# A change to a kernel

A Trainium2 kernel in raw Bass. Each change is traced through the code before it is run; then its result is given, and at the end why.

## The inputs

From the reference program:

~~~python
D_MODEL = 1024
BATCH = 1
SEQ = 512
DEPTH = 2
HEAD_DIM = 64
N_A_LAYERS = DEPTH // 2
N_B_LAYERS = DEPTH - N_A_LAYERS
FOX_HEADS = D_MODEL // HEAD_DIM
SWA_Q_HEADS = D_MODEL // HEAD_DIM
SWA_KV_HEADS = SWA_Q_HEADS // 8
SWA_GROUP = SWA_Q_HEADS // SWA_KV_HEADS
WINDOW = 128
Q_BLOCK = 128
D_FF = 4 * D_MODEL
N_BUCKETS = 32
REL_MAX_DIST = 128
NORM_EPS = 1e-6
kernel_name = "yoco_fox_swa_sink_hybrid"
_drawn_inputs = setup_inputs
def setup_inputs(seed: int = 0) -> dict:
    key = jax.random.key(seed)
    ks = jax.random.split(key, 20)
    f32 = jnp.float32
    hw = FOX_HEADS * HEAD_DIM
    qw = SWA_Q_HEADS * HEAD_DIM
    kvw = SWA_KV_HEADS * HEAD_DIM
    def nrm(k, shape, fan_in):
        return jax.random.normal(k, shape, f32) * (fan_in ** -0.5)
    def gain(k, shape):
        return 1.0 + 0.05 * jax.random.normal(k, shape, f32)
    return {
        "x": jax.random.normal(ks[0], (BATCH, SEQ, D_MODEL), f32),
        "g_attn": gain(ks[1], (DEPTH, D_MODEL)),
        "g_mlp": gain(ks[2], (DEPTH, D_MODEL)),
        "w_in_a": nrm(ks[3], (N_A_LAYERS, D_MODEL, 3 * hw + FOX_HEADS), D_MODEL),
        "b_f": 3.0 + 0.5 * jax.random.normal(ks[4], (N_A_LAYERS, FOX_HEADS), f32),
        "gq_a": gain(ks[5], (N_A_LAYERS, HEAD_DIM)),
        "gk_a": gain(ks[6], (N_A_LAYERS, HEAD_DIM)),
        "w_out_a": nrm(ks[7], (N_A_LAYERS, hw, D_MODEL), hw),
        "g_kv": gain(ks[8], (D_MODEL,)),
        "w_kv": nrm(ks[9], (D_MODEL, 2 * kvw), D_MODEL),
        "gk_b": gain(ks[10], (HEAD_DIM,)),
        "w_q_b": nrm(ks[11], (N_B_LAYERS, D_MODEL, qw), D_MODEL),
        "gq_b": gain(ks[12], (N_B_LAYERS, HEAD_DIM)),
        "sinks": 0.5 * jax.random.normal(ks[13], (N_B_LAYERS, SWA_Q_HEADS), f32),
        "rel_bias": 0.2 * jax.random.normal(ks[14], (N_BUCKETS, SWA_Q_HEADS), f32),
        "w_out_b": nrm(ks[15], (N_B_LAYERS, qw, D_MODEL), qw),
        "w_up": nrm(ks[16], (DEPTH, D_MODEL, D_FF), D_MODEL),
        "w_down": nrm(ks[17], (DEPTH, D_FF, D_MODEL), D_FF),
    }
def setup_inputs(seed=0):
    import zlib
    import numpy as np
    out = dict(_drawn_inputs(seed))
    spreads = {}
    factors = {'gq_a': 3.57,
     'gk_a': 3.5,
     'g_kv': 5.081,
     'gk_b': 8.0,
     'gq_b': 8.0,
     'sinks': 64.0,
     'rel_bias': 3.375}
    for name, (base, spread) in spreads.items():
        noise = np.random.default_rng([zlib.crc32(name.encode()), seed]).standard_normal(out[name].shape)
        drawn = base * np.exp(spread * noise) if base else spread * noise
        out[name] = __import__('jax').numpy.asarray(drawn.astype(out[name].dtype))
    for name, factor in factors.items():
        out[name] = (out[name] * factor).astype(out[name].dtype)
    return out
~~~

## The kernel

This version passes the check below. Parts that the changes do not touch are left out, as marked.

~~~python
from contextlib import ExitStack
import numpy as np
import concourse.bass as bass
from concourse import mybir
ALU = mybir.AluOpType
ACT = mybir.ActivationFunctionType
F32 = mybir.dt.float32
F32R = mybir.dt.float32r
AX_X = mybir.AxisListType.X
P = 128
D = 1024
T = 512
HD = 64
HEADS = 16
PAIRS = HEADS // 2
# ... lines 16 to 24 left out
UNIT = 2048
U_V = 0
U_PAIR = 4
# ... lines 28 to 30 left out
U_KV = 48
U_Q = 49
N_UNITS = 89
FILL_V, FILL_ATTN0, FILL_OUT_A, FILL_MLP0, FILL_KV, FILL_Q, FILL_OUT_B, FILL_MLP1 = range(8)
GAIN = {FILL_V: 0, FILL_ATTN0: 0, FILL_Q: 1, FILL_MLP0: 2, FILL_MLP1: 3, FILL_KV: 4}
# ... lines 36 to 60 left out
def build(nc, x, g_attn, g_mlp, w_in_a, b_f, gq_a, gk_a, w_out_a, g_kv, w_kv, gk_b,
          w_q_b, gq_b, sinks, rel_bias, w_out_b, w_up, w_down, consts, out):
    with ExitStack() as ctx:
# ... lines 64 to 80 left out
        stage = sb("stage", [P, 2, UNIT])
        w_hi = sb("w_hi", [P, 2, UNIT], F32R)
        w_lo = sb("w_lo", [P, 2, UNIT], F32R)
# ... lines 84 to 119 left out
        v_all = at("v_all", [P, PAIRS, TB, P], F32, area)
# ... lines 121 to 160 left out
        w_hi_ready = sem("w_hi_ready")
        w_lo_ready = sem("w_lo_ready")
# ... lines 163 to 234 left out
        swa_scores_done = sem("swa_scores_done")
        swa_sinks_done = sem("swa_sinks_done")
        swa_sinks_ready = sem("swa_sinks_ready")
        swa_probs_ready = sem("swa_probs_ready")
        swa_out_done = sem("swa_out_done")
        swa_den_ready = sem("swa_den_ready")
        swa_recip_step = sem("swa_recip_step")
        swa_recip_refined = sem("swa_recip_refined")
        swa_v_ready = sem("swa_v_ready")
        swa_out_stored = sem("swa_out_stored")
        u_ready = sem("u_ready")
        r_made = sem("r_made")
        r_hi_ready = sem("r_hi_ready")
        r_lo_ready = sem("r_lo_ready")
        fin_ready = sem("fin_ready")
        fin_turned = sem("fin_turned")
        out_copied = sem("out_copied")
        out_stored = [sem("out_stored0"), sem("out_stored1")]
        def after(eng, s, count):
            if not (isinstance(count, int) and count <= 0):
                eng.wait_ge(s, count)
        SCORE_BANKS = ((2, 3, 4), (5, 6, 7))
        V_BANKS = (0, 2, 4, 0)
        Q_BANKS = (0, 4, 0, 0, 0, 0, 0, 0)
        block = ctx.enter_context(nc.Block())
# ... lines 260 to 266 stand in the diff
                sp.dma_start(dst, src).then_inc(landed[s], 16)
            sp.dma_start(kept[:], consts[:, 0:C_TEMP]).then_inc(consts_landed, 16)
            w_in = w_in_a[0].rearrange("(k p) n -> p k n", p=P)
            for v in range(4):
                if v == 2:
                    sp.dma_start(ctemp[:], consts[:, C_TEMP:C_ALL]).then_inc(ctemp_landed, 16)
                load(U_V + v, (U_V + v) % 2, w_in[:, :, 2 * D + 256 * v:2 * D + 256 * v + 256], k=KC)
                if v == 0:
                    for b in range(TB):
                        sp.dma_start(x_in[:, b, :], x[0, b * P:(b + 1) * P, :]).then_inc(x_landed[b], 16)
                if v == 1:
                    sp.dma_start(rel[0:N_BUCKETS, :], rel_bias).then_inc(small_landed, 16)
                    sp.dma_start(sinkb[:], sinks[0].partition_broadcast(P)).then_inc(small_landed, 16)
                    sp.dma_start(g_in2[0:16, :], g_mlp.rearrange("l (k p) -> (l k) p", p=P)).then_inc(small_landed, 16)
                    sp.dma_start(g_in2[16:24, :], g_kv.rearrange("(k p) -> k p", p=P)).then_inc(small_landed, 16)
                    for n, g in enumerate((gq_a[0], gk_a[0], gq_b[0], gk_b)):
                        sp.dma_start(g_in2[24 + n:25 + n, :].rearrange("o (t d) -> o t d", t=2),
                                     g[None, None, :].to_broadcast([1, 2, HD])).then_inc(small_landed, 16)
                    sp.wait_ge(wf_zero, 2)
                    sp.dma_start(bf[0:HEADS, :], b_f[0].rearrange("(h o) -> h o", o=1)).then_inc(wf_landed, 16)
                    sp.dma_start(wf[:, :, 0:HEADS], w_in[:, :, 3 * D:3 * D + HEADS]).then_inc(wf_landed, 16)
            def load_pair(i, s):
                slot_free(U_PAIR + i)
                dst = stage[:, s, :].rearrange("p (t k n) -> p t k n", t=2, k=KC)
                for t in range(2):
                    sp.dma_start(dst[:, t], w_in[:, :, bass.ds(i * P + t * D, P)]).then_inc(landed[s], 16)
            with sp.Fori(0, PAIRS // 2) as i:
                for j in range(2):
                    load_pair(2 * i + j, (U_PAIR + j) % 2)
            def load_out(which, w):
                src = w.rearrange("(k p) n -> p k n", p=P)
                with sp.Fori(0, 2) as i:
# ... lines 299 to 301 left out
            def load_mlp(d):
                layer, half = d // 2, d % 2
                up = w_up[layer].rearrange("(k p) n -> p k n", p=P)
                with sp.Fori(0, 4) as i:
# ... lines 306 to 309 left out
                with sp.Fori(0, 4) as i:
                    for j in range(2):
                        u = U_DOWN[d] + j
                        load(u + 2 * i, u % 2, down[:, :, bass.ds(i * 256 + 128 * j, P)], k=FH)
            load_out(0, w_out_a[0])
            load_mlp(0)
            sp.wait_ge(xn_ready, KC * (FILL_OUT_A + 1))
            sp.wait_ge(bias_row_stored, 16)
            hank_src = bass.AP(ext.tensor, 0, [[1, P], [384, HEADS], [1, 2 * WINDOW]])
            sp.dma_start(hank[:], hank_src).then_inc(hank_landed, 16)
            load_mlp(1)
            load(U_KV, U_KV % 2, w_kv.rearrange("(k p) n -> p k n", p=P), k=KC)
            wq = w_q_b[0].rearrange("(k p) n -> p k n", p=P)
            for v in range(4):
                load(U_Q + v, (U_Q + v) % 2, wq[:, :, 256 * v:256 * v + 256], k=KC)
            load_out(1, w_out_b[0])
            load_mlp(2)
            load_mlp(3)
            dst = out[0].rearrange("(b p) n -> p b n", p=P)
            for n in range(KC):
                sp.wait_ge(out_copied, n + 1)
                sp.dma_start(dst[:, :, n * P:(n + 1) * P], out_sb[:, n % 2]).then_inc(out_stored[n % 2], 16)
            for s in range(2):
                sp.wait_ge(out_stored[s], 16 * KC // 2)
        @block.gpsimd
        def _(pool):
# ... lines 336 to 352 stand in the diff
                fox_squares(i, 0)
# ... lines 354 to 364 stand in the diff
            pool.wait_ge(hankel_hi_ready, 1)
            for half in range(2):
                heads = slice(half * HEADS // 2, (half + 1) * HEADS // 2)
                nc.gpsimd.tensor_tensor(hk_lo[:, heads, :], hank[:, heads, :], hk_hi[:, heads, :].bitcast(F32),
                                        ALU.subtract).then_inc(hankel_lo_ready, 1)
                if half == 0:
                    low(U_Q + 2, (U_Q + 2) % 2)
            for j in range(PAIRS - 2):
                low_squares(swa_sq_lo, swa_sq_hi, 0, swa_squared, j + 4, swa_squares_split)
                if j % 2 == 1:
                    u = U_Q + 3 + j // 2
                    low(u, u % 2)
# ... lines 377 to 383 stand in the diff
        @block.scalar
        def _(act):
# ... lines 386 to 392 stand in the diff
                act.wait_ge(h_written, h_base + c + 1)
                after(act, norm_accumulated, 9 * q + c if not (q == 0 and isinstance(c, int) and c < 2) else 0)
                src = hT[:, bass.ds(c, 1), :].rearrange("p a n -> p (a n)")
                nc.scalar.activation(sqt[:, slot, :], src, ACT.Square).then_inc(norm_squared, 1)
            def norm_rstd(q):
                act.wait_ge(norm_summed, q + 1)
                nc.scalar.activation(rst[:, 0, :], ps[:, 7, :], ACT.Ln, bias=EPS).then_inc(norm_ln_step, 1)
                act.wait_ge(norm_ln_step, 2 * q + 1)
                nc.scalar.activation(rst[:, 0, :], rst[:, 0, :], ACT.Exp, scale=-0.5).then_inc(norm_ln_step, 1)
                act.wait_ge(norm_ln_step, 2 * q + 2)
                nc.scalar.activation(sqt[:, 0, :], rst[:, 0, :], ACT.Square).then_inc(norm_rstd_ready, 1)
            def fill_hi():
                for c in range(KC):
                    act.wait_ge(xhat_ready, c + 1)
                    if c < KC - 1:
                        act.wait_ge(v_chunk_used, c + 1)
                    else:
                        act.wait_ge(w_used, U_V + 4)
                    nc.scalar.activation(xn_hi[:, c, :], x_hat[:, c, :], ACT.Identity,
                                         scale=gains[:, c:c + 1]).then_inc(xn_hi_ready, 1)
            def h_hi(fill, h_base, c):
                act.wait_ge(h_written, h_base + c + 1)
                src = hT[:, bass.ds(c, 1), :].rearrange("p a n -> p (a n)")
                dst = xn_hi[:, bass.ds(c, 1), :].rearrange("p a n -> p (a n)")
                nc.scalar.activation(dst, src, ACT.Identity,
                                     scale=gains[:, bass.ds(8 * GAIN[fill] + c, 1)]).then_inc(xn_hi_ready, 1)
            split(1, 0, 0)
            act.wait_ge(constants_ready, 1)
            for c in range(KC):
                h_hi(FILL_V, 0, c)
                if 2 <= c < 6:
# ... lines 424 to 430 stand in the diff
                norm_square(0, 0, c, c % 2)
                if c == 3:
                    split(2, 2, 0)
            norm_rstd(0)
            split(2, 3, 1)
            act.wait_ge(bias_row_ready, 1)
            act.dma_start(ext, ext_sb[:]).then_inc(bias_row_stored, 16)
            split(2 + 2, 4, 0)
            fill_hi()
            split(2 + 2, 5, 1)
            act.wait_ge(gate_projected, 1)
            act.wait_ge(bias_row_stored, 16)
            nc.scalar.activation(ct[:, 0, :], ps[:, 6, :], ACT.Identity, bias=bf[:, 0:1]).then_inc(gate_scalar_step, 1)
            act.wait_ge(gate_scalar_step, 1)
            nc.scalar.activation(ct[:, 1, :], ct[:, 0, :], ACT.Abs).then_inc(gate_scalar_step, 1)
            act.wait_ge(gate_scalar_step, 2)
            nc.scalar.activation(ct[:, 1, :], ct[:, 1, :], ACT.Exp, scale=-1.0).then_inc(gate_scalar_step, 1)
            act.wait_ge(gate_scalar_step, 3)
            nc.scalar.activation(ct[:, 1, :], ct[:, 1, :], ACT.Ln, bias=1.0).then_inc(gate_scalar_step, 1)
            def fox_square(i, t):
                if t == 0:
                    act.wait_ge(fox_q_projected, i + 1)
                else:
                    act.wait_ge(w_used, U_PAIR + i + 1)
                after(act, fox_normed, 2 * i - 1 + t)
                nc.scalar.activation(raw[:, t, :], ps[:, t, :], ACT.Copy)
                ins = nc.scalar.activation(sqt[:, t, :], ps[:, t, :], ACT.Square)
                if not (isinstance(i, int) and i == 0):
                    after(act, fox_summed, 2 * i + t)
                    ins = nc.scalar.activation(fox_sq_hi[:], ps[:, t, :], ACT.Square)
                ins.then_inc(fox_squared, 1)
            def fox_rstd(i, t):
# ... lines 463 to 465 left out
                nc.scalar.activation(rst[:, t, :], rst[:, t, :], ACT.Exp, scale=-0.5).then_inc(fox_ln_step, 1)
                act.wait_ge(fox_ln_step, 4 * i + 2 * t + 2)
                nc.scalar.activation(sqt[:, t, :], rst[:, t, :], ACT.Square).then_inc(fox_rstd_ready, 1)
            def fox_hi(i):
                act.wait_ge(fox_normed, 2 * i + 2)
                for e in range(2):
                    after(act, fox_scores_done, 2 * i - 1 + e)
                    own = slice(64 * e, 64 * e + 64)
                    nc.scalar.activation(qk_hi[own, :, e, :], qkn[own], ACT.Copy).then_inc(fox_hi_ready, 1)
            def fox_cross(i):
                for e in range(2):
                    own, other = slice(64 * e, 64 * e + 64), slice(64 - 64 * e, 128 - 64 * e)
                    nc.scalar.activation(qk_x[own, 0, e, :], qkn[own, 0, :], ACT.Copy)
                    nc.scalar.activation(qk_x[other, 1, e, :], qkn[own, 1, :], ACT.Copy).then_inc(fox_cross_ready, 1)
            def fox_exp(j, e):
                act.wait_ge(fox_scores_done, 2 * j + e + 1)
                after(act, fox_out_done, 2 * j - 1 + e)
# ... lines 483 to 490 left out
            def reciprocal(dst, den, done, n):
                nc.scalar.activation(dst, den, ACT.Ln).then_inc(done, 1)
                act.wait_ge(done, 2 * n + 1)
                nc.scalar.activation(dst, dst, ACT.Exp, scale=-1.0).then_inc(done, 1)
            def fox_den(j):
                for e in range(2):
                    act.wait_ge(fox_out_done, 2 * j + e + 1)
                    own, other = slice(64 * e, 64 * e + 64), slice(64 - 64 * e, 128 - 64 * e)
                    after(act, fox_out_stored, 2 * j)
                    ins = nc.scalar.activation(ct[own, 3, :], ps[other, 4 + 3 * e, :], ACT.Copy)
# ... lines 501 to 503 left out
            def fox_step(i, landed_count, s):
                fox_square(i, 0)
                split(landed_count, U_PAIR + i + 1, s)
# ... lines 507 to 519 left out
            def out_hi(which, ready, c):
                act.wait_ge(ready, 2 * c + 2)
                nc.scalar.activation(o_hi[which][:, c, :], o_t[:, c, :], ACT.Copy).then_inc(xn_hi_ready, 1)
            fox_step(1, 2 + 4, 0)
            with act.Fori(1, 3) as t:
# ... lines 525 to 528 left out
            split(2 + 8 + 1, U_PAIR + 9, 1)
            SLOT = 5
            def split_units(u0, n):
                with act.Fori(0, n // 2) as t:
# ... lines 533 to 540 left out
            act.wait_ge(fox_v_ready, PAIRS)
            out_hi(0, fox_out_stored, KC - 1)
            def out_units(which, q, fill, h_base):
                with act.Fori(0, 2) as t:
# ... lines 545 to 553 left out
            def mlp_up(d):
                def unit(i, s, count):
                    split(count, U_UP[d] + i + 2, (U_UP[d] + s) % 2)
                    act.wait_ge(u_ready, 8 * d + i + 1)
                    nc.scalar.activation(r_hi[:, bass.ds(2 * i, 2), :], qkn[:], ACT.Square, scale=0.5
                                         ).then_inc(r_hi_ready, 1)
                c = [(U_UP[d] + j + 2) // 2 + SLOT for j in range(2)]
                with act.Fori(0, 4) as t:
# ... lines 562 to 566 left out
            with act.Fori(0, 4) as t:
# ... lines 568 to 572 left out
            def query_hi(c):
                if c < KC - 1:
                    act.wait_ge(kv_chunk_used, c + 1)
                else:
                    act.wait_ge(w_used, U_KV + 1)
# ... lines 578 to 583 left out
            def swa_square(m, raw):
                act.wait_ge(swa_raw_ready, m + 1)
                after(act, swa_rstd_refined, 2 * m)
                ins = nc.scalar.activation(sqt[:, 0, :], raw, ACT.Square, scale=0.5)
                if m >= 3:
                    ins = nc.scalar.activation(swa_sq_hi[:], raw, ACT.Square, scale=0.5)
                ins.then_inc(swa_squared, 1)
            def swa_rstd(m):
                act.wait_ge(swa_summed, m + 1)
                after(act, swa_normed, m)
                nc.scalar.activation(q_rst[:], ps[:, 1, :], ACT.Ln, bias=EPS).then_inc(swa_ln_step, 1)
                act.wait_ge(swa_ln_step, 2 * m + 1)
                nc.scalar.activation(q_rst[:], q_rst[:], ACT.Exp, scale=-0.5).then_inc(swa_ln_step, 1)
                act.wait_ge(swa_ln_step, 2 * m + 2)
                nc.scalar.activation(sqt[:, 0, :], q_rst[:], ACT.Square).then_inc(swa_rstd_ready, 1)
            def swa_hi(i):
                act.wait_ge(swa_normed, i + 2)
                after(act, swa_scores_done, TB * i)
                for e in range(2):
                    own = slice(64 * e, 64 * e + 64)
                    ins = nc.scalar.activation(q_hl[own, e, :], qkn[own, 0, :], ACT.Copy)
                ins.then_inc(swa_hi_ready, 1)
            def swa_exp(j, kb):
                act.wait_ge(swa_scores_done, TB * j + kb + 1)
                after(act, swa_out_done, 2 * j)
# ... lines 609 to 612 left out
            def swa_sink(j, e):
                act.wait_ge(swa_sinks_done, 2 * j + e + 1)
                after(act, swa_den_ready, 2 * j)
# ... lines 616 to 622 left out
            def swa_rec(j):
                act.wait_ge(swa_den_ready, 2 * j + 2)
                after(act, swa_out_stored, 2 * j)
                reciprocal(q_rec[:], qkn[:, 1, :], swa_recip_step, j)
            def split_q(v):
                u = U_Q + v
# ... lines 629 to 633 left out
            nc.scalar.activation(hk_hi[:], hank[:], ACT.Copy).then_inc(hankel_hi_ready, 1)
            swa_square(1, q_raw[:, 0, :])
            act.wait_ge(swa_normed, 1)
            for g in range(2):
                for half in range(2):
                    ins = nc.scalar.activation(kd_hi[64 * half:64 * half + 64, g, :], qkn[64 * g:64 * g + 64, 1, :],
                                               ACT.Copy)
# ... lines 641 to 645 left out
            for j in range(PAIRS - 1):
# ... lines 647 to 652 left out
                if j + 2 < PAIRS:
# ... lines 654 to 667 left out
            for n in range(KC):
# ... lines 669 to 671 left out
                if n >= 1:
                    turn_out = n - 1
                    act.wait_ge(fin_turned, turn_out + 1)
                    after(act, out_stored[turn_out % 2], 16 * (turn_out // 2))
                    nc.scalar.activation(out_sb[:, turn_out % 2], ps[:, 6 + turn_out % 2, :].rearrange(
                        "p (b n) -> p b n", b=TB), ACT.Copy).then_inc(out_copied, 1)
            act.wait_ge(fin_turned, KC)
            act.wait_ge(out_stored[1], 16 * (KC // 2 - 1))
            nc.scalar.activation(out_sb[:, 1], ps[:, 7, :].rearrange("p (b n) -> p b n", b=TB),
                                 ACT.Copy).then_inc(out_copied, 1)
        @block.vector
        def _(dve):
# ... lines 684 to 687 left out
            def norm_add(q, c, slot):
                dve.wait_ge(norm_squared, KC * q + c + 1)
                dve.wait_ge(norm_accumulated, 9 * q + c + 1)
                V.tensor_tensor(acc, acc, sqt[:, slot, :], ALU.add).then_inc(norm_accumulated, 1)
            def newton(square, mean_square, y, refined, count):
                V.scalar_tensor_tensor(out=square, in0=mean_square, scalar=EPS, in1=square, op0=ALU.add,
                                       op1=ALU.mult).then_inc(refined, 1)
                dve.wait_ge(refined, count - 1)
                V.scalar_tensor_tensor(out=y, in0=square, scalar=-3.0, in1=y, op0=ALU.add,
# ... lines 697 to 707 left out
            def h_lo(fill, c):
                dve.wait_ge(xn_hi_ready, KC * fill + c + 1)
                one = [t[:, bass.ds(c, 1), :].rearrange("p a n -> p (a n)") for t in (hT, xn_hi, xn_lo)]
                V.scalar_tensor_tensor(out=one[2], in0=one[0], scalar=gains[:, bass.ds(8 * GAIN[fill] + c, 1)],
                                       in1=one[1].bitcast(F32), op0=ALU.mult, op1=ALU.subtract).then_inc(xn_ready, 1)
            def out_lo(which, fill, c):
                dve.wait_ge(xn_hi_ready, KC * fill + c + 1)
                V.tensor_tensor(o_lo[which][:, c, :], o_t[:, c, :], o_hi[which][:, c, :].bitcast(F32),
                                ALU.subtract).then_inc(xn_ready, 1)
# ... lines 717 to 725 left out
            V.tensor_tensor(ext_sb[:], ps[0:HEADS, 6, 0:384], ctemp[0:HEADS, C_NEG - C_TEMP:C_NEG - C_TEMP + 384],
                            ALU.add).then_inc(bias_row_ready, 1)
# ... lines 728 to 733 left out
            for n, scale in enumerate((-0.5 * float(HD) ** -0.5, -0.5, 0.25 * float(HD) ** -0.5, 0.25)):
                V.tensor_scalar(half_gains[:, n:n + 1], gains[:, 40 + n:41 + n], scale, None, ALU.mult)
# ... lines 736 to 739 left out
            V.tensor_tensor(wf_lo[:], wf[:], wf_hi[:].bitcast(F32), ALU.subtract).then_inc(wf_split, 1)
# ... lines 741 to 745 left out
            V.tensor_tensor(pick[:], ident[0:64, 0:HEADS], ident[0:64, 32:32 + HEADS], ALU.add)
# ... lines 747 to 759 left out
            for c in range(KC):
                dve.wait_ge(xn_hi_ready, KC * FILL_ATTN0 + c + 1)
                V.scalar_tensor_tensor(out=xn_lo[:, c, :], in0=x_hat[:, c, :], scalar=gains[:, c:c + 1],
                                       in1=xn_hi[:, c, :].bitcast(F32), op0=ALU.mult, op1=ALU.subtract
# ... lines 764 to 766 left out
            for e in range(2):
                rows = slice(64 - 64 * e, 128 - 64 * e)
# ... lines 769 to 774 left out
            V.scalar_tensor_tensor(out=ct[:, 1, :], in0=ct[:, 0, :], scalar=0.0, in1=ct[:, 1, :],
                                   op0=ALU.min, op1=ALU.subtract).then_inc(gate_vector_step, 1)
            dve.wait_ge(gate_vector_step, 2)
            V.tensor_tensor_scan(out=ct[:, 2, :], data0=ct[:, 3, :], data1=ct[:, 1, :], initial=0.0,
                                 op0=ALU.mult, op1=ALU.subtract).then_inc(gate_vector_step, 1)
# ... lines 780 to 782 left out
            V.tensor_tensor(c_split[32:64, :], ct[0:32, 2, :], c_split[0:32, :].bitcast(F32),
                            ALU.subtract).then_inc(gate_vector_step, 1)
            dve.wait_ge(gate_vector_step, 5)
            def fox_c(i):
                for e in range(2):
                    after(dve, fox_scores_done, 2 * i - 1 + e)
                    V.tensor_scalar(qk_hi[64 - 64 * e:128 - 64 * e, 1, e, :], c_split[:].bitcast(F32),
                                    pick[:, bass.ds(2 * i + e, 1)], None, ALU.mult).then_inc(fox_c_ready, 1)
            def fox_vx(i):
                after(dve, fox_out_done, 2 * i)
# ... lines 793 to 796 left out
            def fox_norm(i, t):
                dve.wait_ge(fox_rstd_ready, 2 * i + t + 1)
                newton(sqt[:, t, :], ps[:, t, :], rst[:, t, :], fox_rstd_refined, 4 * i + 2 * t + 2)
                after(dve, fox_cross_ready, 2 * i)
                V.scalar_tensor_tensor(out=qkn[:, t, :], in0=raw[:, t, :], scalar=half_gains[:, t:t + 1],
                                       in1=rst[:, t, :], op0=ALU.mult, op1=ALU.mult).then_inc(fox_normed, 1)
            def fox_lo(i):
                for e in range(2):
                    dve.wait_ge(fox_hi_ready, 2 * i + e + 1)
                    own, other = slice(64 * e, 64 * e + 64), slice(64 - 64 * e, 128 - 64 * e)
                    V.tensor_tensor(qk_x[other, 0, e, :], qkn[own, 0, :], qk_hi[own, 0, e, :].bitcast(F32), ALU.subtract)
                    V.tensor_tensor(qk_x[own, 1, e, :], qkn[own, 1, :], qk_hi[own, 1, e, :].bitcast(F32),
                                    ALU.subtract).then_inc(fox_lo_ready, 1)
            def fox_max(j):
                for e in range(2):
                    dve.wait_ge(fox_max_scores_done, 2 * j + e + 1)
                    after(dve, fox_diag_ready, 2 * j - 1 + e)
# ... lines 814 to 818 left out
                    after(dve, fox_scores_done, 2 * j - 1 + e)
# ... lines 820 to 822 left out
            def reciprocal(y, den, refined, n):
# ... lines 824 to 826 left out
                V.scalar_tensor_tensor(out=y, in0=den, scalar=2.0, in1=y, op0=ALU.add, op1=ALU.mult).then_inc(refined, 1)
                dve.wait_ge(refined, 2 * n + 2)
            def fox_out(j):
                dve.wait_ge(fox_recip_step, 2 * j + 2)
                reciprocal(ct[:, 2, :], ct[:, 3, :], fox_recip_refined, j)
                for e in range(2):
                    own = slice(64 * e, 64 * e + 64)
# ... lines 834 to 852 left out
            with dve.Fori(1, 3) as t:
# ... lines 854 to 862 left out
            def add_chunk(bank, c):
                dst = hT[:, bass.ds(c, 1), :].rearrange("p a n -> p (a n)")
                V.tensor_tensor(dst, dst, ps[:, bank, :], ALU.add).then_inc(h_written, 1)
            def add_out(which, q, fill):
                acc_zero()
                with dve.Fori(0, 2) as t:
# ... lines 869 to 876 left out
            def mlp_up(d):
                scale = rst[:, 0:1, :].to_broadcast([P, 2, T])
                with dve.Fori(0, 4) as t:
                    for j in range(2):
                        i = 2 * t + j
                        dve.wait_ge(w_used, U_UP[d] + i + 1)
                        V.scalar_tensor_tensor(out=qkn[:], in0=ps[:, 2 * j:2 * j + 2, :], scalar=0.0, in1=scale,
# ... lines 884 to 889 left out
                        V.tensor_tensor(r_lo[:, bass.ds(2 * i, 2), :], sqt[:],
                                        r_hi[:, bass.ds(2 * i, 2), :].bitcast(F32), ALU.subtract).then_inc(r_lo_ready, 1)
                        dve.wait_ge(r_lo_ready, 8 * d + i + 1)
            def mlp_down(d, q=None, fill=None):
                if q is not None:
                    acc_zero()
                with dve.Fori(0, 4) as t:
# ... lines 897 to 914 left out
            def swa_query_raw(i):
                if i % 2 == 0:
                    dve.wait_ge(swa_q_projected, i // 2 + 1)
                else:
                    dve.wait_ge(w_used, U_Q + i // 2 + 1)
# ... lines 920 to 925 left out
            def swa_lo(i):
                dve.wait_ge(swa_hi_ready, i + 2)
                after(dve, swa_scores_done, TB * i)
                for e in range(2):
                    own, other = slice(64 * e, 64 * e + 64), slice(64 - 64 * e, 128 - 64 * e)
                    ins = V.tensor_tensor(q_hl[other, e, :], qkn[own, 0, :], q_hl[own, e, :].bitcast(F32), ALU.subtract)
                ins.then_inc(swa_lo_ready, 1)
            dve.wait_ge(w_used, U_KV + 1)
# ... lines 934 to 943 left out
            for g in range(2):
                for half in range(2):
                    ins = V.tensor_tensor(kd_lo[64 * half:64 * half + 64, g, :], qkn[64 * g:64 * g + 64, 1, :],
                                          kd_hi[64 * g:64 * g + 64, g, :].bitcast(F32), ALU.subtract)
# ... lines 948 to 955 left out
            def swa_max(j):
                for e in range(2):
                    dve.wait_ge(swa_max_scores_done, 2 * j + e + 1)
                    after(dve, swa_diag_ready, 2 * j - 1 + e)
# ... lines 960 to 968 left out
                    after(dve, swa_sinks_done, 2 * j - 1 + e)
# ... lines 970 to 972 left out
            def swa_den(j):
                for e in range(2):
                    dve.wait_ge(swa_out_done, 2 * j + e + 1)
                    dve.wait_ge(swa_sinks_ready, 2 * j + e + 1)
                    own, other = slice(64 * e, 64 * e + 64), slice(64 - 64 * e, 128 - 64 * e)
                    V.tensor_tensor(qkn[own, 1, :], ps[other, 6 + e, :], psink[e][other, :], ALU.add).then_inc(swa_den_ready, 1)
            def swa_out(j):
                dve.wait_ge(swa_recip_step, 2 * j + 2)
                reciprocal(q_rec[:], qkn[:, 1, :], swa_recip_refined, j)
                for e in range(2):
                    own = slice(64 * e, 64 * e + 64)
                    V.tensor_tensor(o_t[own, j, :], ps[own, 6 + e, :], q_rec[own, :], ALU.mult).then_inc(swa_out_stored, 1)
            for j in range(PAIRS - 1):
# ... lines 986 to 989 left out
                if j + 2 < PAIRS:
# ... lines 991 to 1007 left out
            for n in range(KC):
                dve.wait_ge(w_used, U_DOWN[3] + n + 1)
                after(dve, fin_turned, n - 1)
                V.tensor_tensor(qkn[:, n % 2, :], hT[:, n, :], ps[:, 4 + n % 2, :], ALU.add).then_inc(fin_ready, 1)
        @block.tensor
        def _(pe):
            mm = nc.tensor.matmul
            def three(out_, st_hi, st_lo, mv_hi, mv_lo, start, stop):
                mm(out_, st_hi, mv_hi, start=start, stop=False)
                mm(out_, st_hi, mv_lo, start=False, stop=False)
                return mm(out_, st_lo, mv_hi, start=False, stop=stop)
            pe.wait_ge(consts_landed, 16)
            pe.wait_ge(gain_landed, 16)
            nc.tensor.transpose(ps[:, 7, 0:16], g_in[:], ident[0:16, 0:16]).then_inc(gains_turned, 1)
            for b in range(TB):
                pe.wait_ge(x_landed[b], 16)
                for c in range(KC):
                    if b == 0 and c == KC - 1:
                        pe.wait_ge(constants_ready, 1)
                    ins = nc.tensor.transpose(ps[:, c, b * P:(b + 1) * P], x_in[:, b, c * P:(c + 1) * P], ident)
                    if b == TB - 1:
                        ins.then_inc(x_turned, 1)
            def norm_sum(q):
                pe.wait_ge(norm_accumulated, 9 * q + 9)
                mm(ps[:, 7, :], ones_d, acc, start=True, stop=True).then_inc(norm_summed, 1)
            pe.wait_ge(h_written, 2)
# ... lines 1034 to 1040 stand in the diff
                wl = w_lo[:, s, :].rearrange("p (k n) -> p k n", k=KC)
                for k in range(KC):
                    if v == 0:
                        pe.wait_ge(xn_ready, k + 1)
                    if (v, k) == (1, 5):
                        pe.wait_ge(ctemp_landed, 16)
                        pe.wait_ge(small_landed, 16 * 8)
                        mm(ps[0:HEADS, 6, 0:384], rel[0:N_BUCKETS, :],
                           ctemp[0:N_BUCKETS, C_HOT - C_TEMP:C_HOT - C_TEMP + 384], start=True, stop=True).then_inc(bias_row_made, 1)
                    if (v, k) == (1, 6):
                        norm_sum(0)
                    if (v, k) == (2, 3):
                        pe.wait_ge(norm_refined, 2)
                        for b in range(TB):
                            ins = mm(ps[:, 7, b:b + 1], rst[:, 0, b * P:(b + 1) * P], ident[:, 0:1], start=True, stop=True)
                        ins.then_inc(v_rstd_turned, 1)
                        pe.wait_ge(bias_row_ready, 1)
                        nc.tensor.transpose(ps[:, 6, 0:28], g_in2[:], ident[0:28, 0:28]).then_inc(gains_turned, 1)
                    for b in range(TB):
                        o = ps[:, V_BANKS[v] + b // 2, 256 * (b % 2):256 * (b % 2) + 256]
                        xs = slice(b * P, (b + 1) * P)
                        ins = three(o, xn_hi[:, k, xs], xn_lo[:, k, xs], wh[:, k, :], wl[:, k, :],
                                    k == 0 and b % 2 == 0, k == KC - 1 and b % 2 == 1)
                    if v == 3 and k < KC - 1:
                        ins.then_inc(v_chunk_used, 1)
                ins.then_inc(w_used, 1)
            pe.wait_ge(wf_split, 2)
            pe.wait_ge(constants_ready, 3)
            for k in range(KC):
                pe.wait_ge(xn_ready, KC * FILL_ATTN0 + k + 1)
                ins = three(ps[:, 6, :], wf_hi[:, k, :], wf_lo[:, k, :], xn_hi[:, k, :], xn_lo[:, k, :],
                            k == 0, k == KC - 1)
            ins.then_inc(gate_projected, 1)
# ... lines 1074 to 1080 stand in the diff
                for k in range(KC):
                    if k == 2 and sum_before is not None:
                        fox_sum(*sum_before)
                    ins = three(ps[:, t, :], wh[:, t, k], wl[:, t, k], xn_hi[:, k, :], xn_lo[:, k, :], k == 0, k == KC - 1)
                ins.then_inc(w_used if t else fox_q_projected, 1)
            def fox_sum(i, t):
                if isinstance(i, int) and i == 0:
                    pe.wait_ge(fox_squared, t + 1)
                    mm(ps[:, t, :], blk, sqt[:, t, :], start=True, stop=True).then_inc(fox_summed, 1)
                else:
                    pe.wait_ge(fox_squares_split, 2 * i + t - 1)
                    mm(ps[:, t, :], blk_r[:], fox_sq_hi[:], start=True, stop=False)
                    mm(ps[:, t, :], blk_r[:], fox_sq_lo[:], start=False, stop=True).then_inc(fox_summed, 1)
            def fox_max_scores(j):
                def tile(e, qb, bank, c0, start=True):
                    n = (qb + 1) * P
                    mm(ps[:, bank, c0:c0 + n], qk_hi[:, 0, e, qb * P:(qb + 1) * P], qk_hi[:, 1, e, 0:n],
                       start=start, stop=False)
                for e in range(2):
                    b0, b1, b2 = SCORE_BANKS[e]
                    pe.wait_ge(fox_hi_ready, 2 * j + e + 1)
                    pe.wait_ge(fox_c_ready, 2 * j + e + 1)
                    tile(e, 3, b0, 0)
                    mm(ps[:, b0, 3 * P:], ident_r[:], maskA_r[:], start=False, stop=True)
                    tile(e, 2, b1, 0)
# ... lines 1106 to 1108 left out
                for e in range(2):
                    b2 = SCORE_BANKS[e][2]
                    after(pe, fox_out_stored, 2 * j - 1 + e)
                    tile(e, 1, b2, 0)
                    mm(ps[:, b2, P:2 * P], ident_r[:], maskA_r[:], start=False, stop=True).then_inc(fox_max_scores_done, 1)
            def fox_scores(j):
                pe.wait_ge(fox_lo_ready, 2 * j + 2)
                pe.wait_ge(fox_cross_ready, 2 * j + 2)
                for e in range(2):
                    pe.wait_ge(fox_diag_ready, 2 * j + e + 1)
                    b0, b1, b2 = SCORE_BANKS[e]
                    for kb, bank, c0, start in ((0, b0, 0, True), (3, b1, 0, True), (1, b1, P, False), (2, b2, 0, True)):
                        n = (TB - kb) * P
                        o = ps[:, bank, c0:c0 + n]
                        ks, qs = slice(kb * P, (kb + 1) * P), slice(kb * P, T)
# ... lines 1124 to 1129 left out
                            mm(ps[:, bank, 0:2 * P].rearrange("p (a n) -> p a n", a=2), ident_r[:],
                               maskT_r[:, None, :].to_broadcast([P, 2, P]), start=False, stop=True)
                    ins.then_inc(fox_scores_done, 1)
            def fox_pv(j):
                pe.wait_ge(fox_v_ready, j + 1)
                for e in range(2):
                    pe.wait_ge(fox_probs_ready, 2 * j + e + 1)
                    for kb, src in ((0, 0), (1, 640), (2, 1024), (3, 512)):
                        n = (TB - kb) * P
                        ins = mm(ps[:, 4 + 3 * e, kb * P:T], vx[:, kb, HD * e:HD * e + P], pT[:, e, src:src + n],
                                 start=(kb == 0), stop=(kb == TB - 1))
                    ins.then_inc(fox_out_done, 1)
            pe.wait_ge(ones_ready, 2)
            proj_pair(0, 0, 0)
            proj_pair(0, 0, 1, (0, 0))
            def fox_step(i, s):
                proj_pair(i, s, 0, (0, 1) if isinstance(i, int) and i == 1 else None)
                fox_max_scores(i - 1)
                proj_pair(i, s, 1, (i, 0))
                fox_scores(i - 1)
                fox_sum(i, 1)
                fox_pv(i - 1)
            fox_step(1, 1)
            with pe.Fori(1, 4) as t:
# ... lines 1154 to 1160 stand in the diff
                    if k_waits:
                        pe.wait_ge(xn_ready, KC * fill + k + 1)
                    for n in range(2):
                        ins = three(ps[:, banks + n, :], wh[:, k, n * P:(n + 1) * P], wl[:, k, n * P:(n + 1) * P],
                                    m[0][:, k, :], m[1][:, k, :], k == 0, k == KC - 1)
                ins.then_inc(w_used, 1)
            def out_piece(which, j, halves, steps):
                u = U_OUT[which] + j
                fill = [FILL_OUT_A, FILL_OUT_B][which]
# ... lines 1170 to 1176 stand in the diff
                                    o_hi[which][:, k, :], o_lo[which][:, k, :], k == 0, k == KC - 1)
                if steps[-1] == KC - 1:
                    ins.then_inc(w_used, 1)
            def proj_out_rest(which):
                h_base = [8, 32][which]
                u = U_OUT[which]
                for j in range(2, 4):
                    pe.wait_ge(h_written, h_base + 2 * (j - 1))
                    unit_d(u + j, (u + j) % 2, 2 * (j % 2), m=(o_hi[which], o_lo[which]))
            def mlp_up(d, fill, k_waits, q=None):
                u = U_UP[d]
                if q is not None:
                    pe.wait_ge(h_written, 14 if d == 0 else 38)
                unit_d(u, u % 2, 0, fill, k_waits)
                if q is not None:
                    norm_sum(q)
                    pe.wait_ge(h_written, 16 if d == 0 else 40)
                unit_d(u + 1, (u + 1) % 2, 2)
                with pe.Fori(1, 4) as t:
                    for j in range(2):
# ... lines 1197 to 1203 stand in the diff
                    if d is not None and k % 2 == 0:
                        pe.wait_ge(r_lo_ready, 8 * d + k // 2 + 1)
                    ins = three(ps[:, bank, :], wh[:, k, :], wl[:, k, :], r_hi[:, k, :], r_lo[:, k, :],
                                k == 0, k == FH - 1)
                ins.then_inc(w_used, 1)
            H_BASE = [16, 24, 40, 48]
            def mlp_down(d):
                u = U_DOWN[d]
                pe.wait_ge(h_written, H_BASE[d])
                down_unit(u, u % 2, 4, d)
                down_unit(u + 1, (u + 1) % 2, 5)
                with pe.Fori(1, 4) as t:
                    for j in range(2):
                        pe.wait_ge(h_written, H_BASE[d] + 2 * t + j - 1)
                        down_unit(u + j + 2 * t, (u + j) % 2, 4 + j)
            both = range(2)
            pe.wait_ge(fox_rstd_refined, 4 * PAIRS - 1)
            out_piece(0, 0, both, range(0, 3))
            fox_max_scores(PAIRS - 1)
            out_piece(0, 0, both, range(3, 5))
            fox_scores(PAIRS - 1)
            fox_pv(PAIRS - 1)
            out_piece(0, 0, both, range(5, 7))
            out_piece(0, 1, both, range(0, 3))
            out_piece(0, 0, both, range(7, 8))
            out_piece(0, 1, both, range(3, 8))
            proj_out_rest(0)
            mlp_up(0, FILL_MLP0, True, 1)
            mlp_down(0)
# ... lines 1233 to 1239 stand in the diff
                if k == 3:
                    norm_sum(2)
                pe.wait_ge(xn_ready, KC * FILL_KV + k + 1)
                three(ps[:, 1, :], wh[:, k, 0:P], wl[:, k, 0:P], xn_hi[:, k, :], xn_lo[:, k, :], k == 0, k == KC - 1)
                ins = three(ps[:, 2, :], wh[:, k, P:2 * P], wl[:, k, P:2 * P], xn_hi[:, k, :], xn_lo[:, k, :],
                            k == 0, k == KC - 1)
                ins.then_inc(kv_chunk_used if k < KC - 1 else w_used, 1)
            def swa_proj(i, k_waits=False, sum_before=None, ks=range(KC)):
                v, n = i // 2, i % 2
# ... lines 1249 to 1255 stand in the diff
                wh = w_hi[:, s, :].rearrange("p (k n) -> p k n", k=KC)
                wl = w_lo[:, s, :].rearrange("p (k n) -> p k n", k=KC)
                for k in ks:
                    if k_waits:
                        pe.wait_ge(xn_ready, KC * FILL_Q + k + 1)
                    if sum_before is not None and k == sum_before[1]:
                        swa_sum(sum_before[0])
                    ins = three(ps[:, bank, :], wh[:, k, n * P:(n + 1) * P], wl[:, k, n * P:(n + 1) * P],
                                xn_hi[:, k, :], xn_lo[:, k, :], k == 0, k == KC - 1)
                if ks[-1] == KC - 1:
                    ins.then_inc(w_used if n else swa_q_projected, 1)
            def swa_sum(m):
                pe.wait_ge(swa_squared, m + 1)
                if m == 0:
                    pe.wait_ge(swa_raw_ready, 1)
                after(pe, swa_rstd_refined, 2 * m - 1)
                if m < 3:
                    mm(ps[:, 1, :], blk, sqt[:, 0, :], start=True, stop=True).then_inc(swa_summed, 1)
                else:
                    pe.wait_ge(swa_squares_split, m - 2)
                    mm(ps[:, 1, :], blk_r[:], swa_sq_hi[:], start=True, stop=False)
                    mm(ps[:, 1, :], blk_r[:], swa_sq_lo[:], start=False, stop=True).then_inc(swa_summed, 1)
            def swa_max_scores(j):
                g = j // (PAIRS // 2)
                pe.wait_ge(swa_lo_ready, j + 2)
                after(pe, swa_sinks_ready, 2 * j)
# ... lines 1282 to 1297 left out
            def swa_scores(j):
                g = j // (PAIRS // 2)
                pe.wait_ge(swa_diag_ready, 2 * j + 2)
                for kb in range(TB):
                    n = 2 * P if kb < TB - 1 else P
                    ks, qs = slice(kb * P, (kb + 1) * P), slice(kb * P, kb * P + n)
# ... lines 1304 to 1312 left out
            def swa_pv(j):
                g = j // (PAIRS // 2)
                after(pe, swa_out_stored, 2 * j)
# ... lines 1316 to 1332 left out
            for j in range(PAIRS - 1):
# ... lines 1334 to 1336 left out
                elif j + 2 < PAIRS:
                    swa_proj(j + 2, False, (j + 2, 2))
                if j == 6:
                    pe.wait_ge(swa_raw_ready, PAIRS + 1)
                    out_piece(1, 0, range(1), range(0, 4))
                    swa_sum(PAIRS)
# ... lines 1343 to 1345 left out
                if j == PAIRS // 2:
# ... lines 1347 to 1349 left out
            swa_max_scores(PAIRS - 1)
            pe.wait_ge(swa_rstd_refined, 2 * PAIRS + 1)
            out_piece(1, 0, range(1, 2), range(0, 4))
            swa_scores(PAIRS - 1)
            swa_pv(PAIRS - 1)
            pe.wait_ge(swa_sinks_ready, 2 * PAIRS)
# ... lines 1356 to 1364 left out
            def turn_out(n):
                pe.wait_ge(fin_ready, n + 1)
                after(pe, out_copied, n - 1)
# ... lines 1368 to 1370 left out
            for n in range(KC):
                after(pe, fin_ready, n - 1)
# ... lines 1373 to 1393 left out
~~~

## The check

Each version is built for the chip and then run in the instruction-level simulator with its race detector on. The run must end, and the outputs must be finite and agree with the reference within bounds. A version can fail by a data race, a semaphore race, a deadlock, NaN or inf, wrong values, a read of memory that it has not written, or a refusal by the build. The simulator fills memory that was never written with NaN and refuses most reads of bytes that still belong to an earlier tile.

## Change 1, to the kernel above

~~~diff
--- before.py
+++ after.py
@@ -260,7 +260,7 @@
         @block.sync
         def _(sp):
             def slot_free(u):
-                after(sp, w_lo_ready, u - 1)
+                after(sp, w_lo_ready, 16 * (u - 1))
             def load(u, s, src, **shape):
                 slot_free(u)
                 dst = stage[:, s, :].rearrange("p (k n) -> p k n", **shape)
@@ -336,17 +336,13 @@
             nc.gpsimd.memset(wf[:], 0.0).then_inc(wf_zero, 1)
             def low(u, s):
                 pool.wait_ge(w_hi_ready, u + 1)
-                for q in range(4):
-                    c = slice(q * UNIT // 4, (q + 1) * UNIT // 4)
-                    ins = nc.gpsimd.tensor_tensor(w_lo[:, s, c], stage[:, s, c], w_hi[:, s, c].bitcast(F32),
-                                                  ALU.subtract)
-                ins.then_inc(w_lo_ready, 1)
+                pool.dma_start(w_lo[:, s, :], stage[:, s, :], accum_op=ALU.add).then_inc(w_lo_ready, 16)
             def low_squares(lo, hi, t, ready, count, split):
                 pool.wait_ge(ready, count)
                 nc.gpsimd.tensor_tensor(lo[:], sqt[:, t, :], hi[:].bitcast(F32), ALU.subtract).then_inc(split, 1)
             def fox_squares(i, t):
                 low_squares(fox_sq_lo, fox_sq_hi, t, fox_squared, 2 * i + t + 1, fox_squares_split)
-            with pool.Fori(0, U_PAIR // 2 + 1) as i:
+            for i in range(0, U_PAIR // 2 + 1):
                 low(2 * i, 0)
                 low(2 * i + 1, 1)
             def fox_step(i, s):
@@ -354,11 +350,11 @@
                 low(U_PAIR + i + 1, s)
                 fox_squares(i, 1)
             fox_step(1, 0)
-            with pool.Fori(1, PAIRS // 2) as t:
+            for t in range(1, PAIRS // 2):
                 fox_step(2 * t, 1)
                 fox_step(2 * t + 1, 0)
             low(U_PAIR + PAIRS + 1, 1)
-            with pool.Fori((U_PAIR + PAIRS + 2) // 2, (U_Q + 1) // 2) as i:
+            for i in range((U_PAIR + PAIRS + 2) // 2, (U_Q + 1) // 2):
                 low(2 * i, 0)
                 low(2 * i + 1, 1)
             low(U_Q + 1, (U_Q + 1) % 2)
@@ -377,7 +373,7 @@
             u = U_Q + PAIRS // 2 + 2
             low(u, u % 2)
             assert (u + 1) % 2 == 0
-            with pool.Fori((u + 1) // 2, N_UNITS // 2) as i:
+            for i in range((u + 1) // 2, N_UNITS // 2):
                 low(2 * i, 0)
                 low(2 * i + 1, 1)
             low(N_UNITS - 1, 0)
@@ -386,7 +382,8 @@
             def split(count, u, s):
                 act.wait_ge(landed[s], 16 * count)
                 after(act, w_used, u - 1)
-                nc.scalar.activation(w_hi[:, s, :], stage[:, s, :], ACT.Copy).then_inc(w_hi_ready, 1)
+                nc.scalar.activation(w_hi[:, s, :], stage[:, s, :], ACT.Copy)
+                nc.scalar.activation(w_lo[:, s, :], stage[:, s, :], ACT.Copy, scale=-1.0).then_inc(w_hi_ready, 1)
             act.preload_act_table_set("natural_log_exp_and_others")
             act.dma_start(g_in[:], g_attn.rearrange("l (k p) -> (l k) p", p=P)).then_inc(gain_landed, 16)
             def norm_square(q, h_base, c, slot):
@@ -424,7 +421,8 @@
                     if c == 2:
                         act.wait_ge(landed[1], 16)
                     quarter = slice((c - 2) * UNIT // 4, (c - 1) * UNIT // 4)
-                    ins = nc.scalar.activation(w_hi[:, 1, quarter], stage[:, 1, quarter], ACT.Copy)
+                    nc.scalar.activation(w_hi[:, 1, quarter], stage[:, 1, quarter], ACT.Copy)
+                    ins = nc.scalar.activation(w_lo[:, 1, quarter], stage[:, 1, quarter], ACT.Copy, scale=-1.0)
                     if c == 5:
                         ins.then_inc(w_hi_ready, 1)
             for c in range(KC):
@@ -1034,7 +1032,7 @@
             for v in range(4):
                 u = U_V + v
                 s = u % 2
-                pe.wait_ge(w_lo_ready, u + 1)
+                pe.wait_ge(w_lo_ready, 16 * (u + 1))
                 if v == 3:
                     pe.wait_ge(v_stored, 1)
                 wh = w_hi[:, s, :].rearrange("p (k n) -> p k n", k=KC)
@@ -1074,7 +1072,7 @@
             pe.wait_ge(v_stored, 4)
             def proj_pair(i, s, t, sum_before=None):
                 if t == 0:
-                    pe.wait_ge(w_lo_ready, U_PAIR + i + 1)
+                    pe.wait_ge(w_lo_ready, 16 * (U_PAIR + i + 1))
                 after(pe, fox_rstd_refined, 4 * i - 3 + 2 * t)
                 wh = w_hi[:, s, :].rearrange("p (t k n) -> p t k n", t=2, k=KC)
                 wl = w_lo[:, s, :].rearrange("p (t k n) -> p t k n", t=2, k=KC)
@@ -1154,7 +1152,7 @@
                 fox_step(2 * t, 0)
                 fox_step(2 * t + 1, 1)
             def unit_d(u, s, banks, fill=None, k_waits=False, m=(xn_hi, xn_lo)):
-                pe.wait_ge(w_lo_ready, u + 1)
+                pe.wait_ge(w_lo_ready, 16 * (u + 1))
                 wh = w_hi[:, s, :].rearrange("p (k n) -> p k n", k=KC)
                 wl = w_lo[:, s, :].rearrange("p (k n) -> p k n", k=KC)
                 for k in range(KC):
@@ -1170,7 +1168,7 @@
                 wh = w_hi[:, u % 2, :].rearrange("p (k n) -> p k n", k=KC)
                 wl = w_lo[:, u % 2, :].rearrange("p (k n) -> p k n", k=KC)
                 for k in steps:
-                    pe.wait_ge(w_lo_ready, u + 1)
+                    pe.wait_ge(w_lo_ready, 16 * (u + 1))
                     pe.wait_ge(xn_ready, KC * fill + k + 1)
                     for n in halves:
                         ins = three(ps[:, 2 * j + n, :], wh[:, k, n * P:(n + 1) * P], wl[:, k, n * P:(n + 1) * P],
@@ -1197,7 +1195,7 @@
                         pe.wait_ge(u_ready, 8 * d + 2 * t + j - 1)
                         unit_d(u + j + 2 * t, (u + j) % 2, 2 * j)
             def down_unit(u, s, bank, d=None):
-                pe.wait_ge(w_lo_ready, u + 1)
+                pe.wait_ge(w_lo_ready, 16 * (u + 1))
                 wh = w_hi[:, s, :].rearrange("p (k n) -> p k n", k=FH)
                 wl = w_lo[:, s, :].rearrange("p (k n) -> p k n", k=FH)
                 for k in range(FH):
@@ -1233,7 +1231,7 @@
             mlp_up(1, FILL_MLP0, False)
             mlp_down(1)
             s = U_KV % 2
-            pe.wait_ge(w_lo_ready, U_KV + 1)
+            pe.wait_ge(w_lo_ready, 16 * (U_KV + 1))
             wh = w_hi[:, s, :].rearrange("p (k n) -> p k n", k=KC)
             wl = w_lo[:, s, :].rearrange("p (k n) -> p k n", k=KC)
             for k in range(KC):
@@ -1249,7 +1247,7 @@
                 u = U_Q + v
                 s = u % 2
                 if n == 0:
-                    pe.wait_ge(w_lo_ready, u + 1)
+                    pe.wait_ge(w_lo_ready, 16 * (u + 1))
                 if i != 1:
                     after(pe, swa_raw_ready, {0: 0, 2: 2}.get(i, i + 1))
                 bank = Q_BANKS[i]
~~~

### Trace

1. The hunks in order.
   - `slot_free`: threshold on `w_lo_ready` becomes `16 * (u - 1)`.
   - `low`: four Pool subtractions become one `pool.dma_start(w_lo[:, s, :], stage[:, s, :], accum_op=ALU.add)`, which adds 16 to `w_lo_ready`. Three Pool `Fori` loops become Python loops, as does the one in the pair steps.
   - `split`: a second activation writes `w_lo` with `scale=-1.0`, and the `w_hi_ready` increment moves onto it.
   - The quarters of unit 1 get the same second activation.
   - PE waits in the V units, `proj_pair`, `unit_d`, `out_piece`, `down_unit`, the KV unit and `swa_proj` are scaled by 16.

2. Is the arithmetic right? ACT writes hi = round(w) to `w_hi` and the Copy of w with scale -1.0 to `w_lo`, also F32R. Rounding that is symmetric in sign makes this -hi. The DMA then leaves -hi + w in `w_lo`, the same residue as the removed subtraction `stage - w_hi`. Nothing here points to wrong numbers.

3. Who writes `w_lo` before the accumulate reads it? `split(u)` issues both activations and increments on the second. The Trainium skill gives ScalarE a strict FIFO queue, and the Pool wait `w_hi_ready, u + 1` covers the later one. For unit 1 the quarters c = 2..5 write elements 0-511, 512-1023, 1024-1535, 1536-2047, and the increment sits on the last. All 2048 elements of the slot are written, so no NaN enters.

4. Can ACT overwrite `w_lo` while PE reads it? Unit u and unit u-2 share slot u % 2. `after(act, w_used, u - 1)` asks that units 0 to u-2 be used. At u = 2 the value is 1, at u = 49 it is 48, at u = 88 it is 87. PE is finished with the old contents in each case, provided that PE's own entry wait was sound. That wait is tested in step 7.

5. Are the Python loops equivalent? `range(0, 3)` gives units 0 to 5. `fox_step(1, 0)` adds unit 6; t = 1, 2, 3 give steps 2 to 7 and units 7 to 12; the next call gives 13. `range(7, 25)` gives 14 to 49, and `low(U_Q + 1)` gives 50. The j loop and the tail call bring it to 55; `range(28, 44)` gives 56 to 87, and the last call 88. That is 89 units, each once and in order. The final count is 89 * 16 = 1424, and the largest PE wait, u = 88, is 16 * 89 = 1424. Counts close, so no wait lacks its increments.

6. Is the DMA legal? It is issued from Pool. The Trainium skill puts accumulating and casting DMAs on that software path, and says that a float32r destination always casts. Source and destination are SBUF of shape [128, 2048]. Whether the builder accepts an accumulate combined with this cast is not stated. No refusal follows from the printed lines, but some doubt about the build remains.

7. What may be in flight together on `w_lo_ready`? The removed subtractions ran on Pool, and each increment of 1 followed its unit. Now `low(u)` only issues the DMA; nothing in `low` waits for it to land. `low(u + 1)` waits only for `w_hi_ready, u + 2`. That comes from `split(u + 1)`, whose waits are `landed[(u + 1) % 2]` and `w_used >= u`. The latter covers units 0 to u-1 and so, where PE takes the units one after another, does not depend on the DMA of unit u.
   First trip: unit 0 gets `split(1, 0, 0)`, then Pool issues DMA 0 into slot 0. Unit 1 gets its quarters at c = 2..5 with no `w_used` wait and no wait on `w_lo_ready`; Pool then issues DMA 1 into slot 1. Nothing orders DMA 0's completion before DMA 1's issue.
   PE for v = 0 waits `w_lo_ready >= 16`. Those 16 may be some increments from DMA 0 and the rest from DMA 1. For example, 13 engines of DMA 0 and 3 of DMA 1 give 16 while parts of slot 0 still hold -hi.

8. Could queue order close this? Both DMAs are issued by Pool. The Trainium skill says that each of 16 engines posts its own +1, that DMAs on one queue are not ordered in completion, and that two in flight sharing a semaphore can pass an earlier threshold early. It asks for one semaphore per in-flight slot. The unchanged loader has `landed[s]`, one per slot, and `out_stored` is split by slot too. `w_lo_ready` is one semaphore for both slots, so queue order closes nothing.

9. Does it persist? Middle trip, u = 14: DMA 15 can be issued once `w_used >= 14`, that is units 0 to 13 used, while DMA 14 may still be running. PE waits `16 * 15 = 240`, which both DMAs can supply. At u = 88 no later DMA follows, but DMA 87 may be in flight beside it; the threshold 1424 is the full total there, so that one wait is sound. Most others are not.

10. The other waiter: `slot_free(2)` waits `w_lo_ready >= 16` before SP loads unit 2 over `stage[:, 0]`. DMA 0 reads that buffer. A mixture of increments from DMAs 0 and 1 can release the load while DMA 0 is still reading. The same ambiguous wait would also leave a memory race on `stage` and on `w_lo`, as consequences of the semaphore fault.

11. Neighbours: the removed Pool subtractions stood before `fox_squares` and the `hk_lo` pieces. Those have their own waits (`fox_squared`, `hankel_hi_ready`) and touch other buffers. Nothing else leaned on the removed blocking.

12. Weighing. Thresholds and unit counts close, so a deadlock is not expected, and the values are right when the DMA has landed. The shared count is ambiguous from units 0 and 1 on, because the order of the two DMAs is absent from the program itself rather than dependent on timing. A detector should report the wait being met by different increments. The memory races follow from that wait and rank behind it; a build refusal of the accumulating float32r DMA is possible but unsupported. The forecast is a semaphore race on `w_lo_ready`.

Verdict before the run: it fails with a semaphore race (chance of passing: 6 in 100).

### Result

The version failed with a semaphore race.

~~~text
SemaphoreRace: Pool (I-525) increments semaphore 111:w_lo_ready from 16 to 32 and is not ordered after SP (I-142)'s wait for it >= 16, which can be met by Pool (I-523) (incremented it to 16) and also by this update: on hardware the wait may pass after either.
~~~

## Trying a fix

Steps 7 and 10 found it: SP's `slot_free(2)` wait (I-142, 16) can count increments of I-525, unit 1's DMA, beside I-523's. Every `w_lo_ready` waiter shares this; making `low` await the earlier units' 16 * u before issuing cures all.

~~~diff
--- before.py
+++ after.py
@@ -337,4 +337,5 @@
             def low(u, s):
                 pool.wait_ge(w_hi_ready, u + 1)
+                after(pool, w_lo_ready, 16 * u)
                 pool.dma_start(w_lo[:, s, :], stage[:, s, :], accum_op=ALU.add).then_inc(w_lo_ready, 16)
             def low_squares(lo, hi, t, ready, count, split):
~~~

Each DMA is now issued after all 16 * u earlier increments, so none of its own can stand in for one that a lower threshold counts. Unit 0 skips the wait; unit 88 asks for 1408, which 88 DMAs supply, and a DMA in flight needs nothing further from Pool, so no deadlock is expected. What remains is the value of the accumulate: if the cast to float32r rounds the source before the add, the residue is lost and the outputs may miss their bounds. Chance of passing: 77 in 100.

The patched version passed the check.

The run confirms that the count is no longer ambiguous and that the outputs stay within bounds; the patched version was not run on a chip. The patch cures the fault and gives up the overlap of neighbouring units' DMAs, which one semaphore per slot would keep. "Every `w_lo_ready` waiter shares this" is too wide: PE's wait for unit 88, at 1424, asks for the full total and was sound. The waits at 96 to 192, by PE for units 5 to 11 and by `slot_free` for units 7 to 13, were sound too. For i from 1 to 7, Pool issues the DMA of unit `U_PAIR + i + 1` only after `fox_squares(i, 0)`, which waits for a square that ACT computes once PE is past its wait for unit `U_PAIR + i`.

## Why change 1 failed

A count identifies finished transfers only if no later transfer on that semaphore can add to it early. The Trainium skill's DMA page says that each of 16 engines posts its own +1, and reports stale reads on trn2 from two DMAs sharing a semaphore; a chip is exposed too (not run). Before the change, Pool's in-order subtractions raised the count one unit after another.

The trace in hindsight. The forecast was right. Step 7 decided it, and step 10 found the waiter that the run reported; step 7's PE wait is equally exposed. Step 8 holds as well. Step 7's general statement that `low(u + 1)` does not depend on the DMA of unit u is too wide: for u from 5 to 11 the wait in `fox_squares` puts it after that DMA. For units 0 and 1 the statement holds.

The total of 1424 and the ranges 0 to 5, 14 to 49 and 56 to 87 hold. Step 5 skips the call for unit 51: the printed lines between units 50 and 55 are `low(U_Q + 1)` for 50, `low(U_Q + 2, (U_Q + 2) % 2)` for 51, the j loop for 52 to 54 and the tail call for 55.

Step 2 assumed symmetric rounding, and step 6 left the accumulating float32r DMA in doubt. The failing version got past the build, and the patched version, with the same DMA, passed the check of values in the simulator.

To carry over. When a compute instruction's increment is replaced by a DMA's, check whether the next DMA on that semaphore can be issued, by any engine, before the first has landed; if so, intermediate thresholds no longer identify which transfer finished.
